# Reordered tail of the unit list, earlier low-part work, and a split last output block with finer layer-norm statistics

A Trainium2 kernel in raw Bass, reviewed for correctness before it was run.

## The reference

~~~python
import jax, jax.numpy as jnp
from jax import lax
import numpy as np
D_MODEL = 1024
BATCH = 1
SEQ = 1024
DEPTH = 1
DEC_BATCH = 8
DEC_SEQ = 16
PAST_LEN = 1024
CHUNK = 64
D_MIX = D_MODEL
D_ATTN = D_MIX // 2
D_POOL = D_MIX - D_ATTN
HEAD_DIM = 64
N_Q_HEADS = D_ATTN // HEAD_DIM
N_KV_HEADS = 2
Q_PER_KV = N_Q_HEADS // N_KV_HEADS
D_KV = N_KV_HEADS * HEAD_DIM
WINDOW = 128
WIN_CHUNKS = WINDOW // CHUNK
ROPE_THETA = 10000.0
POOL_WINDOWS = (2, 4, 8, 16)
N_POOL_GROUPS = len(POOL_WINDOWS)
POOL_GROUP = D_POOL // N_POOL_GROUPS
POOL_HIST = max(POOL_WINDOWS) - 1
D_IN = D_ATTN + 2 * D_KV + D_ATTN + D_POOL + D_POOL
LN_EPS = 1e-5
DN_ALPHA = (2 * DEPTH) ** 0.25
DN_BETA = (8 * DEPTH) ** -0.25
NEG_INF = -1e30
kernel_name = "hybrid_swa_sink_pool_streaming_step"
def _layer_norm(x):
    xf = x.astype(jnp.float32)
    mu = jnp.mean(xf, axis=-1, keepdims=True)
    var = jnp.mean(jnp.square(xf - mu), axis=-1, keepdims=True)
    return (xf - mu) * lax.rsqrt(var + LN_EPS)
def _rope(t, pos):
    half = HEAD_DIM // 2
    inv = ROPE_THETA ** (-jnp.arange(half, dtype=jnp.float32) / half)
    ang = pos.astype(jnp.float32)[:, None] * inv[None, :]
    cos = jnp.cos(ang)[None, :, None, :]
    sin = jnp.sin(ang)[None, :, None, :]
    tf = t.astype(jnp.float32)
    t1, t2 = tf[..., :half], tf[..., half:]
    return jnp.concatenate([t1 * cos - t2 * sin, t2 * cos + t1 * sin], axis=-1).astype(t.dtype)
def _front(x, c, pos, w_ada, b_ada, w_in):
    B, L, _ = x.shape
    mod = jax.nn.silu(c) @ w_ada + b_ada
    shift, scale, gate = jnp.split(mod, 3, axis=-1)
    h = (_layer_norm(x) * (1.0 + scale[:, None, :].astype(jnp.float32))
         + shift[:, None, :].astype(jnp.float32)).astype(x.dtype)
    proj = h @ w_in
    cuts = np.cumsum([D_ATTN, D_KV, D_KV, D_ATTN, D_POOL])
    q, k, v, g_attn, u, g_pool = jnp.split(proj, cuts, axis=-1)
    q = _rope(q.reshape(B, L, N_Q_HEADS, HEAD_DIM), pos)
    k = _rope(k.reshape(B, L, N_KV_HEADS, HEAD_DIM), pos)
    v = v.reshape(B, L, N_KV_HEADS, HEAD_DIM)
    return q, k, v, g_attn, u, g_pool, gate
def _sink_attention(q, k, v, q_pos, k_pos, sinks):
    B, N, Lq = q.shape[:3]
    qg = q.reshape(B, N, Lq, N_KV_HEADS, Q_PER_KV, HEAD_DIM)
    s = jnp.einsum('bnqhgd,bnkhd->bnhgqk', qg, k).astype(jnp.float32) * (HEAD_DIM ** -0.5)
    dc = (q_pos // CHUNK)[:, :, None] - (k_pos // CHUNK)[:, None, :]
    mask = (k_pos[:, None, :] >= 0) & (dc >= 0) & (dc <= WIN_CHUNKS)
    s = jnp.where(mask[None, :, None, None], s, NEG_INF)
    sk = sinks.astype(jnp.float32).reshape(N_KV_HEADS, Q_PER_KV)[None, None, :, :, None, None]
    m = jnp.maximum(jnp.max(s, axis=-1, keepdims=True), sk)
    p = jnp.exp(s - m)
    p = (p / (jnp.sum(p, axis=-1, keepdims=True) + jnp.exp(sk - m))).astype(v.dtype)
    o = jnp.einsum('bnhgqk,bnkhd->bnqhgd', p, v)
    return o.reshape(B, N, Lq, D_ATTN)
def _attn_prompt(q, k, v, sinks):
    B, T = q.shape[:2]
    n_c = T // CHUNK
    qb = q.reshape(B, n_c, CHUNK, N_Q_HEADS, HEAD_DIM)
    def band(t):
        tb = t.reshape(B, n_c, CHUNK, N_KV_HEADS, HEAD_DIM)
        tp = jnp.pad(tb, ((0, 0), (WIN_CHUNKS, 0), (0, 0), (0, 0), (0, 0)))
        return jnp.concatenate([tp[:, j:j + n_c] for j in range(WIN_CHUNKS + 1)], axis=2)
    kp = jnp.arange(-WIN_CHUNKS * CHUNK, T, dtype=jnp.int32).reshape(n_c + WIN_CHUNKS, CHUNK)
    k_pos = jnp.concatenate([kp[j:j + n_c] for j in range(WIN_CHUNKS + 1)], axis=1)
    q_pos = jnp.arange(T, dtype=jnp.int32).reshape(n_c, CHUNK)
    o = _sink_attention(qb, band(k), band(v), q_pos, k_pos, sinks)
    return o.reshape(B, T, D_ATTN)
def _attn_sample(q, k_all, v_all, q_pos, k_pos, sinks):
    o = _sink_attention(q[:, None], k_all[:, None], v_all[:, None], q_pos[None], k_pos[None], sinks)
    return o[:, 0]
def _pool_mix(u, hist, pos0, w_pool, pool_scale):
    B, L, _ = u.shape
    P = hist.shape[1]
    ue = jnp.concatenate([hist, u], axis=1).astype(jnp.float32)
    cs = jnp.pad(jnp.cumsum(ue, axis=1), ((0, 0), (1, 0), (0, 0)))
    pos = pos0 + jnp.arange(L, dtype=jnp.int32)
    outs = []
    for g, w in enumerate(POOL_WINDOWS):
        sl = slice(g * POOL_GROUP, (g + 1) * POOL_GROUP)
        s = cs[:, P + 1:P + 1 + L, sl] - cs[:, P + 1 - w:P + 1 - w + L, sl]
        cnt = jnp.minimum(pos + 1, w).astype(jnp.float32)
        outs.append(s / cnt[None, :, None])
    d = (jnp.concatenate(outs, axis=-1) - u.astype(jnp.float32)).reshape(B, L, N_POOL_GROUPS, POOL_GROUP)
    z = jnp.einsum('blgc,gcd->blgd', d, w_pool.astype(jnp.float32)).reshape(B, L, D_POOL)
    return (z * pool_scale.astype(jnp.float32)).astype(u.dtype)
def _back(x, o_attn, g_attn, o_pool, g_pool, gate, w_out, ln_g, ln_b):
    mixed = jnp.concatenate([o_attn * jax.nn.silu(g_attn), o_pool * jax.nn.silu(g_pool)], axis=-1)
    y = mixed @ w_out
    r = DN_ALPHA * x + gate[:, None, :] * y
    return (_layer_norm(r) * ln_g.astype(jnp.float32) + ln_b.astype(jnp.float32)).astype(x.dtype)
def setup_inputs(seed: int = 0) -> dict:
    key = jax.random.key(seed)
    ks = jax.random.split(key, 16)
    f32 = jnp.float32
    rows = min(WINDOW, PAST_LEN)
    nrm = lambda k, s, sc: jax.random.normal(k, s, f32) * sc
    w_in = nrm(ks[7], (DEPTH, D_MODEL, D_IN), D_MODEL ** -0.5)
    v0 = D_ATTN + D_KV
    w_in = w_in.at[:, :, v0:v0 + D_KV].multiply(DN_BETA)
    return {
        "x_prompt": nrm(ks[0], (BATCH, SEQ, D_MODEL), 1.0),
        "x_sample": nrm(ks[1], (DEC_BATCH, DEC_SEQ, D_MODEL), 1.0),
        "cache_k": nrm(ks[2], (DEPTH, DEC_BATCH, rows, N_KV_HEADS, HEAD_DIM), 1.0),
        "cache_v": nrm(ks[3], (DEPTH, DEC_BATCH, rows, N_KV_HEADS, HEAD_DIM), DN_BETA),
        "state_pool": nrm(ks[4], (DEPTH, DEC_BATCH, POOL_HIST, D_POOL), 1.0),
        "c_prompt": nrm(ks[5], (BATCH, D_MODEL), 1.0),
        "c_sample": nrm(ks[6], (DEC_BATCH, D_MODEL), 1.0),
        "w_ada": nrm(ks[8], (DEPTH, D_MODEL, 3 * D_MODEL), 0.5 * D_MODEL ** -0.5),
        "b_ada": nrm(ks[9], (DEPTH, 3 * D_MODEL), 0.02),
        "w_in": w_in,
        "attn_sinks": nrm(ks[10], (DEPTH, N_Q_HEADS), 0.5),
        "w_pool": nrm(ks[11], (DEPTH, N_POOL_GROUPS, POOL_GROUP, POOL_GROUP), POOL_GROUP ** -0.5),
        "pool_scale": 1.0 + nrm(ks[12], (DEPTH, D_POOL), 0.1),
        "w_out": nrm(ks[13], (DEPTH, D_MIX, D_MODEL), DN_BETA * D_MIX ** -0.5),
        "ln_g": 1.0 + nrm(ks[14], (DEPTH, D_MODEL), 0.05),
        "ln_b": nrm(ks[15], (DEPTH, D_MODEL), 0.02),
    }
def reference(x_prompt, x_sample, cache_k, cache_v, state_pool, c_prompt, c_sample,
              w_ada, b_ada, w_in, attn_sinks, w_pool, pool_scale, w_out, ln_g, ln_b):
    T = x_prompt.shape[1]
    L = x_sample.shape[1]
    rows = cache_k.shape[2]
    pos_p = jnp.arange(T, dtype=jnp.int32)
    pos_s = PAST_LEN + jnp.arange(L, dtype=jnp.int32)
    k_pos_s = jnp.concatenate([jnp.arange(PAST_LEN - rows, PAST_LEN, dtype=jnp.int32), pos_s])
    yp, ys = x_prompt, x_sample
    nkp, nvp, nup, nks, nvs, nus = [], [], [], [], [], []
    for l in range(DEPTH):
        q, k, v, ga, u, gp, gate = _front(yp, c_prompt, pos_p, w_ada[l], b_ada[l], w_in[l])
        o_a = _attn_prompt(q, k, v, attn_sinks[l])
        hist0 = jnp.zeros((yp.shape[0], POOL_HIST, D_POOL), u.dtype)
        o_p = _pool_mix(u, hist0, 0, w_pool[l], pool_scale[l])
        yp = _back(yp, o_a, ga, o_p, gp, gate, w_out[l], ln_g[l], ln_b[l])
        nkp.append(k[:, -WINDOW:])
        nvp.append(v[:, -WINDOW:])
        nup.append(u[:, -POOL_HIST:])
        q, k, v, ga, u, gp, gate = _front(ys, c_sample, pos_s, w_ada[l], b_ada[l], w_in[l])
        k_all = jnp.concatenate([cache_k[l].astype(k.dtype), k], axis=1)
        v_all = jnp.concatenate([cache_v[l].astype(v.dtype), v], axis=1)
        o_a = _attn_sample(q, k_all, v_all, pos_s, k_pos_s, attn_sinks[l])
        hist = state_pool[l].astype(u.dtype)
        o_p = _pool_mix(u, hist, PAST_LEN, w_pool[l], pool_scale[l])
        ys = _back(ys, o_a, ga, o_p, gp, gate, w_out[l], ln_g[l], ln_b[l])
        nks.append(k_all[:, -rows:])
        nvs.append(v_all[:, -rows:])
        nus.append(jnp.concatenate([hist, u], axis=1)[:, -POOL_HIST:])
    return (yp, ys, jnp.stack(nkp), jnp.stack(nvp), jnp.stack(nup),
            jnp.stack(nks), jnp.stack(nvs), jnp.stack(nus))
_drawn_inputs = setup_inputs
def setup_inputs(seed=0):
    import zlib
    import numpy as np
    out = dict(_drawn_inputs(seed))
    spreads = {}
    factors = {'state_pool': 5.01, 'attn_sinks': 8.0, 'pool_scale': 8.0, 'ln_b': 2.869}
    for name, (base, spread) in spreads.items():
        noise = np.random.default_rng([zlib.crc32(name.encode()), seed]).standard_normal(out[name].shape)
        drawn = base * np.exp(spread * noise) if base else spread * noise
        out[name] = __import__('jax').numpy.asarray(drawn.astype(out[name].dtype))
    for name, factor in factors.items():
        out[name] = (out[name] * factor).astype(out[name].dtype)
    return out
~~~

## The kernel before

This version passed the check below.

Parts that the change does not touch are left out, as marked.

~~~python
import concourse.bass as bass
from concourse import mybir
import numpy as np
F32 = mybir.dt.float32
F32R = mybir.dt.float32r
ALU = mybir.AluOpType
ACT = mybir.ActivationFunctionType
AX = mybir.AxisListType
P = 128
D = 1024
SEQ = 1024
NSEQ = 8
LS = 16
TOK = SEQ + NSEQ * LS
KT = D // P
TILES = TOK // P
NCH = 3
CW = TOK // NCH
PW2 = SEQ - 2 * CW
HD = 64
QB = 64
NQ = 16
WIN = 128
HIST = 15
NSP = NSEQ // 2
NSTEP = NQ + NSP
ALPHA = float(2.0 ** 0.25)
EPS = 1e-5
SCALE = HD ** -0.5
UE = HIST + SEQ
UW = UE + NSEQ * (HIST + LS)
UB = (UW + 7) // 8 * 8
ADA = [0, 2, 1, 3, 4, 5]
K_BLK, V_BLK = 0, 1
GA_BLK = [2, 3, 4, 5]
Q_BLK = [6, 7, 8, 9]
GROUPS = [3, 2, 1, 0]
U_BLK = [10 + 2 * GROUPS.index(g) for g in range(4)]
GP_BLK = [11 + 2 * GROUPS.index(g) for g in range(4)]
NBLK = 18
RAW = 4
XS = 6
KVS = 4
def unit_list():
    units = []
    for c in range(NCH):
        units += [("k", 0, c), ("v", 0, c)]
    units += [("ga", j, c) for j in range(4) for c in range(NCH)]
    units += [("q", j, c) for j in range(4) for c in range(NCH)]
    for s, g in enumerate(GROUPS):
        for c in range(NCH):
            units.append(("u", g, c))
            if s and c == 0:
                units.append(("z", GROUPS[s - 1], 0))
            if s and c == 1:
                units += [("z", GROUPS[s - 1], 1), ("z", GROUPS[s - 1], 2)]
        units += [("gp", g, c) for c in range(NCH - 1)]
        if s == 3:
            units += [("r", row, half) for row in range(2) for half in range(2)]
            units += [("z", g, 0), ("z", g, 1)]
        units.append(("gp", g, NCH - 1))
    units.append(("z", GROUPS[3], NCH - 1))
    return units
UNITS = unit_list()
NU = len(UNITS)
BLOCK_OF = {"k": [K_BLK], "v": [V_BLK], "ga": GA_BLK, "q": Q_BLK, "u": U_BLK, "gp": GP_BLK}
def block_of(n):
    kind, j, _ = UNITS[n]
    return BLOCK_OF[kind][j] if kind in BLOCK_OF else None
LAST_UNIT = {block_of(n): n for n in range(NU) if block_of(n) is not None}
FIRST_UNIT = {block_of(n): n for n in reversed(range(NU)) if block_of(n) is not None}
LAST_PROJ = max(LAST_UNIT.values())
FREED_BY_ACT = ("v", "u", "r")
def freed_count(n):
    act = UNITS[n][0] in FREED_BY_ACT
    return act, sum((UNITS[m][0] in FREED_BY_ACT) == act for m in range(n + 1))
def count(kinds, n):
    return sum(UNITS[m][0] in kinds for m in range(n + 1))
def unit_index(kind, j, c):
    return UNITS.index((kind, j, c))
GATES = [n for n in range(NU) if UNITS[n][0] in ("ga", "gp")]
PLACES = [n for n in range(28, LAST_PROJ) if block_of(n) is not None] + [NU - 1] + [NU + m for m in range(1, 2 * TILES)]
SLOTS = {PLACES[4 * s // 3]: [s] for s in range(NSTEP + 2)}
H_ORDER = [(c, g) for pair in ((0, 1), (2, 3)) for c in range(2) for g in pair] + [(2, g) for g in range(4)]
POOL_LOW = [(c, g) for c, g in H_ORDER if g % 2]
EARLY = 3
def low_count(c, g):
    return sum((x in POOL_LOW) == ((c, g) in POOL_LOW) for x in H_ORDER[:H_ORDER.index((c, g)) + 1])
def keys_of(i):
    if i >= NQ:
        return WIN, LS
    nk = min(i + 1, 3) * QB
    return min(nk, WIN), max(nk - WIN, 0)
def packed(i):
    return 3 <= i < NQ
POOL_WO = (3,)
def wo_low_count(k):
    same = sum((x in POOL_WO) == (k in POOL_WO) for x in range(k + 1))
    return NBLK + same if k in POOL_WO else same
def seconds(i):
    return sum(keys_of(s)[1] > 0 for s in range(i + 1))
def hybrid_step(nc, x_all, cT_d, bT_d, w_ada, w_in, w_out, w_pool, pscale_d, sinkp_d, sinks_d, kcT, vc, kc_tail, vc_tail,
                histT, ln_g, ln_b, ident_d, sel_d, ebc_d, brow_d, cos_d, sin_d,
                y_out, kT_out, vT_out, upT_out, usT_out, kcT_out, vc_out):
    top = [nc.sbuf_base + 31 & ~31]
    def place(name, shape, dt=F32, at=None):
        size = 4
        for s in shape[1:]:
            size *= s
        if at is None:
            at = top[0]
            top[0] = (at + size + 31) & ~31
        return nc.alloc_sbuf_tensor_at(name, shape, dt, offset=at)
    def region(size):
        at = top[0]
        top[0] = (at + size + 31) & ~31
# ... lines 117 to 167 left out
    part = place("part", [P, 2, 512])
    wp = place("wp", [P, 4, P])
    vnew = place("vnew", [LS, NSEQ, P])
    ident = place("ident", [P, P])
    sel = place("sel", [P, 9])
    ebc = place("ebc", [P, 2, P])
    cT = place("cT", [P, KT, 9])
    thc = place("thc", [P, KT, 9])
    cpad = place("cpad", [P, KT, 32])
    bT = place("bT", [P, 24])
    shT = place("shT", [P, KT, 9])
    s1T = place("s1T", [P, KT, 9])
    psc = place("psc", [P, 4])
    psc2 = place("psc2", [P, 4])
    nsp = place("nsp", [P, 4])
    nss = place("nss", [P, 2])
    skp = place("skp", [P, 4])
    sks = place("sks", [P, 2])
    bnst = place("bnst", [P, 2, 12])
    mv = place("mv", [P, 2, 2])
    veps = place("veps", [P, 2 * TILES])
    nmu = place("nmu", [P, 2 * TILES])
    rstd = place("rstd", [P, 2 * TILES])
    nmr = place("nmr", [P, 2 * TILES])
    mhalf = place("mhalf", [P, 1])
    mxs = place("mxs", [P, 2, 4])
    negm = place("negm", [P, 2, 4])
    sdl = place("sdl", [P, 2, 4])
    es = place("es", [P, 2, 4])
    rs = place("rs", [P, 2, 4])
    den = place("den", [P, 2, 4])
    rden = place("rden", [P, 2, 4])
    invc = place("invc", [P, HIST])
    fix = place("fix", [P, HIST])
    proj_ps = nc.alloc_psum_tensor("proj_ps", [P, 3, 512], F32)
    s_ps = nc.alloc_psum_tensor("s_ps", [P, 2, 512], F32)
    t_ps = nc.alloc_psum_tensor("t_ps", [P, 2, 512], F32)
    o_ps = nc.alloc_psum_tensor("o_ps", [P, 512], F32)
# ... lines 206 to 232 left out
    with block as block:
        @block.sync
        def _(sp):
# ... lines 236 to 244 left out
            def load_w(b):
                if b >= RAW:
                    sp.wait_ge(whi_done, b - RAW + 1)
                    sp.wait_ge(wlo_done, b - RAW + 1)
                sp.dma_start(w_raw[:, b % RAW], w_in[b]).then_inc(ld_w[b % RAW], 16)
            def load_w_out(k):
                b = NBLK + k
                sp.wait_ge(whi_done, b - RAW + 1)
                if k < RAW:
                    sp.wait_ge(wlo_done, b - RAW + 1)
                else:
                    sp.wait_ge(wlo_done if k - RAW in POOL_WO else wlo_v, wo_low_count(k - RAW))
                sp.dma_start(wo_raw[:, b % RAW], w_out[k]).then_inc(ld_w[b % RAW], 16)
            def load_kv(p):
# ... lines 259 to 263 left out
            def load_history(s):
                if s == 0:
                    sp.wait_ge(rope_done, 15)
                else:
                    sp.wait_ge(d_done, s)
                    sp.wait_ge(st_u, 32 * s)
                sp.dma_start(samples_u()[:, :, 0:HIST], histT[GROUPS[s]]).then_inc(ld_hist, 16)
            def store_u(s):
                g = GROUPS[s]
                sp.wait_ge(act_free, freed_count(unit_index("u", g, NCH - 1))[1])
                sp.dma_start(upT_out[g], uext[:, UE - HIST:UE]).then_inc(st_u, 16)
                sp.dma_start(usT_out[g], samples_u()[:, :, LS:HIST + LS]).then_inc(st_u, 16)
# ... lines 276 to 312 left out
            load_w(8)
            sp.wait_ge(rope_done, NCH)
            sp.dma_start(kT_out, kT[:, SEQ - WIN:TOK]).then_inc(st_k, 16)
            sp.wait_ge(act_free, NCH)
            sp.dma_start(vT_out, vT[:, SEQ - WIN:TOK]).then_inc(st_v, 16)
            sp.dma_start(kcT_out, kc_tail).then_inc(st_misc, 16)
# ... lines 319 to 342 left out
            for k in range(RAW, KT):
                load_w_out(k)
            sp.wait_ge(unit_done, LAST_PROJ + 1)
            sp.dma_start(lnG[:], ln_g.to_broadcast([P, D])).then_inc(ld_ln, 16)
            sp.dma_start(lnB[:], ln_b.to_broadcast([P, D])).then_inc(ld_ln, 16)
            sp.wait_ge(whi_done, NBLK + KT)
            sp.wait_ge(wlo_v, KT - len(POOL_WO))
            sp.wait_ge(wlo_done, NBLK + len(POOL_WO))
            for t in range(TILES):
                if t >= 2:
                    sp.wait_ge(r_done, 2 * (t - 1))
                sp.dma_start(xf[:, t % 2, :], x_all[t]).then_inc(ld_xf[t % 2], 16)
                if t >= 1:
                    sp.wait_ge(yb_done, t)
                    sp.dma_start(y_out[t - 1], yr[:, (t - 1) % 2, :]).then_inc(st_y[(t - 1) % 2], 16)
            last = TILES - 1
            for half in range(2):
# ... lines 360 to 369 left out
        def _(pe):
            def ada(a, slices=range(KT)):
# ... lines 372 to 380 left out
                if a == 4:
                    pe.wait_ge(act_free, freed_count(EARLY)[1])
                for k in slices:
                    if a < 4 and k % (KT // 2) == 0:
# ... lines 385 to 406 left out
            def wait_bank(n):
                if n == EARLY:
                    pe.wait_ge(ada_evac, 3)
                elif n >= 3:
                    act, v = freed_count(n - 3 if n != EARLY + 3 else 0)
                    pe.wait_ge(act_free if act else dve_free, v)
            def unit(n, slices=range(KT)):
                kind, j, c = UNITS[n]
# ... lines 415 to 417 left out
                if kind == "z":
                    pe.wait_ge(d_done, GROUPS.index(j) + 1)
                    pe.wait_ge(ld_small, 80)
                    dd = sB if j % 2 == 0 else sA
# ... lines 422 to 425 left out
                else:
                    b = block_of(n)
                    w = b % 2
                    if n == FIRST_UNIT[b] and slices[0] == 0:
                        pe.wait_ge(whi_done, b + 1)
                        pe.wait_ge(wlo_done, b + 1)
                    if kind == "k":
                        for k in slices:
# ... lines 434 to 449 left out
            def v_transposes(m):
                pe.wait_ge(vte_done, m - 1) if m >= 2 else pe.wait_ge(xte_hi if m else xte_lo, TILES)
                if m == 0:
                    pe.wait_ge(act_free, NCH)
                for i in range(4):
                    if m < 4:
# ... lines 456 to 462 left out
            def scores(i):
                pe.wait_ge(rope_done, NCH + 3 * NCH + min(QB * i // CW, NCH - 1) + 1)
                if i == 0:
                    pe.wait_ge(ada_evac, 6)
# ... lines 467 to 508 left out
            def values(i):
# ... lines 510 to 536 left out
                        if k2:
                            mm = pe.matmul(o, Vc[0:QB, i, d], PT2[0:QB, 256 * kv:256 * (kv + 1)], start=False, stop=True,
                                           tile_position=(0, HD * kv))
                    else:
                        sp_ = i - NQ
                        for e in range(2):
                            o = o_ps[d, HD * e:HD * (e + 1)]
                            w = slice(P * kv + HD * e, P * kv + HD * (e + 1))
                            pe.matmul(o, Vs[:, sp_, e, d], PT1[:, w], start=True, stop=False, tile_position=(0, HD * kv))
                            mm = pe.matmul(o, vnew[0:LS, 2 * sp_ + e, d], PT2[0:LS, w], start=False, stop=True, tile_position=(0, HD * kv))
                mm.then_inc(pv_done, 1)
            def slot(i):
                if 0 <= i - 2 < NSTEP:
                    values(i - 2)
                if 0 <= i - 1 < NSTEP:
                    p_transposes(i - 1)
                if i < NSTEP:
                    scores(i)
            def output_half(t, halves, k):
                for half in halves:
                    o = proj_ps[:, (NU + 2 * t + half) % 3, :]
                    w = slice(512 * half, 512 * (half + 1))
                    pe.matmul(o, m_hi[:, t % 2, k, :], wo_hi[:, k, w], start=(k == 0), stop=False)
                    pe.matmul(o, m_hi[:, t % 2, k, :], wo_lo[:, k, w], start=False, stop=False)
                    mm = pe.matmul(o, m_lo[:, t % 2, k, :], wo_hi[:, k, w], start=False, stop=(k == KT - 1))
                    if k == KT - 1:
                        mm.then_inc(y_done, 1)
            low, high = range(KT // 2), range(KT // 2, KT)
            ada(0)
            x_transpose(0)
            x_transpose(1)
            ada(1, low)
            x_transpose(2)
            ada(1, high)
            select(0)
            select(1)
            unit(0, low)
            x_transpose(3)
            unit(1, low)
            x_transpose(4)
# ... lines 577 to 579 left out
            select(2)
            ada(3, low)
            unit(2, low)
            ada(3, high)
            x_transpose(7)
            select(3)
            x_transpose(8)
            unit(3, low)
            for n in range(4):
                unit(n, high)
            after = {6: [(v_transposes, 0), (v_transposes, 1)], 7: [(ada, 4), (v_transposes, 2), (v_transposes, 3)],
                     8: [(v_transposes, 4), (v_transposes, 5)], 11: [(ada, 5)]}
            for n in range(4, NU):
                unit(n)
                for f, a in after.get(n, []):
                    f(a)
                for i in SLOTS.get(n, []):
                    slot(i)
            for t in range(TILES):
                pe.wait_ge(mhi_done, t + 1)
                if t == 0:
                    pe.wait_ge(mlo_v, 1)
                    wait_bank(NU)
                    wait_bank(NU + 1)
                    for k in range(KT):
                        pe.wait_ge(whi_done, NBLK + k + 1)
                        pe.wait_ge(wlo_done if k in POOL_WO else wlo_v, wo_low_count(k))
                        output_half(0, (0, 1), k)
                    for i in SLOTS.get(NU, []) + SLOTS.get(NU + 1, []):
                        slot(i)
                    continue
                pe.wait_ge(mlo_p, t)
                for half in range(2):
                    m = 2 * t + half
                    if m < 3:
                        wait_bank(NU + m)
                    else:
                        pe.wait_ge(g_done, m - 2)
                    for k in range(KT):
                        output_half(t, (half,), k)
                    for i in SLOTS.get(NU + m, []):
                        slot(i)
        @block.scalar
        def _(act):
            def normalise(t):
                act.wait_ge(rstd_done, t + 1)
                act.activation(xs[:, t % XS, :], xs[:, t % XS, :], ACT.Identity, bias=nmr[:, t:t + 1], scale=rstd[:, t:t + 1]).then_inc(xn_done, 1)
            def evac_ada(a):
                act.wait_ge(ada_done, a + 1)
                if a >= 2:
                    act.wait_ge(sel_done, min(a - 1, 4))
                act.activation(part[:, a % 2, :], s_ps[:, a % 2, :], ACT.Identity, scale=0.5).then_inc(ada_evac, 1)
            def evac_xt(t):
                if 3 <= t < 6:
                    act.wait_ge(xt_done, 2 * t + 1)
                    act.activation(xnT[:, 0:4, P * t:P * (t + 1)], t_ps[:, 0, :].rearrange("p (k t) -> p k t", t=P), ACT.Copy).then_inc(xte_lo, 1)
                act.wait_ge(xt_done, 2 * t + 2)
                act.activation(xnT[:, 4:8, P * t:P * (t + 1)], t_ps[:, 1, :].rearrange("p (k t) -> p k t", t=P), ACT.Copy).then_inc(xte_hi, 1)
            def h_high(c, groups=range(4)):
                for g in groups:
                    act.wait_ge(hx_done, H_ORDER.index((c, g)) + 1)
                    act.activation(h_hi[:, 2 * g:2 * g + 2, cols(c)], xnT[:, 2 * g:2 * g + 2, cols(c)], ACT.Copy).then_inc(hhi_done, 1)
            def w_high(b):
                act.wait_ge(ld_w[b % RAW], 16 * (b // RAW + 1))
                if b >= 2:
                    act.wait_ge(unit_done, LAST_UNIT[b - 2] + 1)
                act.activation(w_hi[:, b % 2], w_raw[:, b % RAW], ACT.Copy).then_inc(whi_done, 1)
            def evac_unit(n):
                kind, j, c = UNITS[n]
# ... lines 649 to 652 left out
                if kind == "v":
                    act.activation(vT[:, cols(c)], src, ACT.Copy).then_inc(act_free, 1)
                elif kind in ("ga", "gp"):
                    i = GATES.index(n)
                    if i >= 2:
                        act.wait_ge(dve_free, freed_count(GATES[i - 2])[1])
                    act.activation(th[:, i % 2, :], src, ACT.Tanh, scale=0.5).then_inc(th_done, 1)
                elif kind == "u":
# ... lines 661 to 667 left out
                    if c < 2:
                        act.activation(uext[:, HIST + CW * c:HIST + CW * (c + 1)], src, ACT.Copy).then_inc(act_free, 1)
                    else:
                        act.activation(uext[:, HIST + 2 * CW:UE], src[:, 0:PW2], ACT.Copy)
                        act.activation(uext[:, UE:UW].rearrange("p (s t) -> p s t", t=HIST + LS)[:, :, HIST:],
                                       src[:, PW2:CW].rearrange("p (s t) -> p s t", t=LS), ACT.Copy).then_inc(act_free, 1)
                else:
                    if j == 0 and c == 0:
                        act.wait_ge(d_done, 4)
                        act.wait_ge(st_u, 32 * 4)
                    act.activation(gateB[:, j, 512 * c:512 * (c + 1)], proj_ps[:, n % 3, :], ACT.Copy).then_inc(act_free, 1)
            def slot(i):
                if 0 <= i - 1 < NSTEP:
                    k1, _ = keys_of(i - 1)
# ... lines 682 to 700 left out
            def wo_high(k):
                i = NBLK + k
                act.wait_ge(ld_w[i % RAW], 16 * (i // RAW + 1))
                act.activation(wo_hi[:, k, :], wo_raw[:, i % RAW, :], ACT.Copy).then_inc(whi_done, 1)
            def mixed_high(t):
                act.wait_ge(mix_done, 2 * t + 2 if t < TILES - 1 else NSTEP)
                act.wait_ge(dve_free, freed_count(unit_index("z", GROUPS[3], t // 3))[1])
                if t >= 2:
                    act.wait_ge(y_done, 2 * (t - 1))
                act.activation(m_hi[:, t % 2], mixed[:, :, P * t:P * (t + 1)], ACT.Copy).then_inc(mhi_done, 1)
            act.wait_ge(ld_c, 16)
            act.activation(thc[:], cT[:], ACT.Tanh, scale=0.5).then_inc(thc_done, 1)
# ... lines 713 to 741 left out
            h_high(2)
            evac_unit(3)
            w_high(2)
            evac_unit(5)
            w_high(3)
            after = {7: 4, 11: 5}
            for n in range(6, NU):
                b = block_of(n)
                evac_unit(n)
                if n in after:
                    evac_ada(after[n])
                if n == NU - 1:
                    for k in range(1, 4):
                        wo_high(k)
                for i in SLOTS.get(n, []):
                    slot(i)
                if b is not None and LAST_UNIT[b] == n and b + 2 < NBLK:
                    w_high(b + 2)
                if UNITS[n] == ("z", GROUPS[3], 1):
                    mixed_high(0)
                if n == LAST_PROJ:
                    wo_high(0)
            for k in range(4, KT):
                wo_high(k)
            mixed_high(1)
            for m in range(2 * TILES):
                if m % 2 == 0 and 2 <= m // 2 + 1 < TILES:
                    mixed_high(m // 2 + 1)
                for i in SLOTS.get(NU + m, []):
                    slot(i)
        @block.vector
        def _(dve):
            steps = [0]
            def link(ins):
                steps[0] += 1
                ins.then_inc(dve_step, 1)
                dve.wait_ge(dve_step, steps[0])
            def stats(t, src):
                b = t % 2
                dve.bn_stats(bnst[:, b, 0:6], src[:, 0:512])
                link(dve.bn_stats(bnst[:, b, 6:12], src[:, 512:1024]))
                mean_var(t)
            def mean_var(t):
                b = t % 2
                link(dve.bn_aggr(mv[:, b, :], bnst[:, b, :]))
                dve.tensor_scalar(nmu[:, t:t + 1], mv[:, b, 0:1], -1.0, None, ALU.mult)
                dve.tensor_scalar(veps[:, t:t + 1], mv[:, b, 1:2], EPS, None, ALU.add).then_inc(stats_done, 1)
            def x_stats(t):
                dve.wait_ge(ld_x[t % XS], 16 * (t // XS + 1))
                stats(t, xs[:, t % XS, :])
            def w_low(b):
                dve.wait_ge(whi_done, b + 1)
                dve.tensor_tensor(w_lo[:, b % 2], w_raw[:, b % RAW], w_hi[:, b % 2].bitcast(F32), ALU.subtract).then_inc(wlo_done, 1)
            def evac_xt(t):
                dve.wait_ge(xt_done, 2 * t + 1)
                dve.tensor_copy(xnT[:, 0:4, P * t:P * (t + 1)], t_ps[:, 0, :].rearrange("p (k t) -> p k t", t=P)).then_inc(xte_lo, 1)
            def modulation(a):
                dve.wait_ge(sel_done, a + 1)
                if a == 0:
                    dve.wait_ge(ld_id, 48)
                ci = ADA[a]
                dst = shT if ci < 2 else s1T
                k0 = 4 * (ci % 2)
                dve.scalar_tensor_tensor(dst[:, k0:k0 + 4, :], o_ps[:, 0:36].rearrange("p (k s) -> p k s", s=9), 0.0 if ci < 2 else 1.0,
                                         bT[:, 4 * ci:4 * ci + 4].unsqueeze(2).to_broadcast([P, 4, 9]), ALU.add, ALU.add).then_inc(mod_done, 1)
            def h_ops(c, groups=range(4)):
                dve.wait_ge(mod_done, groups[-1] + 1)
# ... lines 809 to 812 left out
                for g in groups:
# ... lines 814 to 816 left out
                    if c < 2:
                        last.then_inc(hx_done, 1)
                if c == 2:
                    link(last)
            def h_samples(half):
                dve.wait_ge(xte_hi, TILES)
                dve.wait_ge(xte_lo, TILES)
                ks = slice(KT // 2 * half, KT // 2 * (half + 1))
                v = xnT[:, ks, SEQ:TOK].rearrange("p k (s t) -> p k s t", t=LS)
                link(dve.tensor_tensor(v, v, s1T[:, ks, 1:9].unsqueeze(3).to_broadcast([P, KT // 2, NSEQ, LS]), ALU.mult))
                dve.tensor_tensor(v, v, shT[:, ks, 1:9].unsqueeze(3).to_broadcast([P, KT // 2, NSEQ, LS]), ALU.add).then_inc(hx_done, 2)
            def h_low(c, groups):
                for g in groups:
# ... lines 830 to 832 left out
            def evac_unit(n):
# ... lines 834 to 837 left out
                if kind in ("k", "q"):
# ... lines 839 to 845 left out
                    dve.stream_shuffle(rt1[:, r, :], src, [(m + 16) % 32 for m in range(32)])
                    dve.tensor_tensor(rt2[:, r, :], src, cosT[:, cols(c)], ALU.mult).then_inc(dve_free, 1)
                    dve.wait_ge(dve_free, freed_count(n)[1])
                    link(dve.tensor_tensor(rt1[:, r, :], rt1[:, r, :], sinT[:, cols(c)], ALU.mult))
                    if kind == "k":
                        dve.tensor_tensor(kT[:, cols(c)], rt1[:, r, :], rt2[:, r, :], ALU.add).then_inc(rope_done, 1)
                        return
                    pw = CW if c < 2 else PW2
# ... lines 854 to 856 left out
                    if c == 2:
                        a, b = (x[:, r, pw:CW].rearrange("p (s t) -> p s t", t=LS) for x in (rt1, rt2))
                        last = dve.tensor_tensor(qS[:, :, j, :], a, b, ALU.add)
                    last.then_inc(rope_done, 1)
                elif kind in ("ga", "gp"):
                    i = count(("ga", "gp"), n) - 1
                    dve.wait_ge(th_done, i + 1)
                    if n == FIRST_UNIT[GA_BLK[0]]:
                        dve.wait_ge(hlo_p, len(POOL_LOW))
                        dve.wait_ge(hhi_done, 12)
                    dst = mixed[:, j if kind == "ga" else 4 + j, cols(c)]
                    dve.scalar_tensor_tensor(dst, th[:, i % 2, :], 1.0, src, ALU.add, ALU.mult).then_inc(dve_free, 1)
                else:
                    dve.wait_ge(unit_done, n + 1)
                    dve.wait_ge(dve_free, freed_count(unit_index("gp", j, c))[1])
                    dst = mixed[:, 4 + j, cols(c)]
                    dve.scalar_tensor_tensor(dst, src, psc2[:, j:j + 1], dst, ALU.mult, ALU.mult).then_inc(dve_free, 1)
            def pool_mean(g):
                w = 2 << g
                s, d = (sA, sB) if g % 2 == 0 else (sB, sA)
                dve.wait_ge(sum_done, GROUPS.index(g) + 1)
                link(dve.tensor_tensor(fix[:, 0:w - 1], s[:, HIST:HIST + w - 1], invc[:, 0:w - 1], ALU.mult))
                dve.scalar_tensor_tensor(d[:, w - 1:SEQ], s[:, HIST + w - 1:UE], 1.0 / w, uext[:, HIST + w - 1:UE], ALU.mult, ALU.subtract)
# ... lines 880 to 882 left out
                dve.scalar_tensor_tensor(d[:, SEQ:TOK].rearrange("p (s t) -> p s t", t=LS), samples(s), 1.0 / w, samples(uext),
                                         ALU.mult, ALU.subtract).then_inc(d_done, 1)
            def evac_v(m):
                dve.wait_ge(vt_done, m + 1)
# ... lines 887 to 894 left out
            def mix(i):
                dve.wait_ge(pv_done, i + 1)
                if i < NQ:
                    g = mixed[:, 0:4, QB * i:QB * (i + 1)]
                    dve.scalar_tensor_tensor(g, o_ps[:, 0:256].rearrange("p (j t) -> p j t", t=QB), 0.5, g, ALU.mult, ALU.mult).then_inc(mix_done, 1)
                else:
                    for e in range(2):
                        t0 = SEQ + LS * (2 * (i - NQ) + e)
                        g = mixed[:, 0:4, t0:t0 + LS]
                        last = dve.scalar_tensor_tensor(g, o_ps[:, HD * e:HD * (e + 1)].rearrange("p (j t) -> p j t", t=LS), 0.5, g, ALU.mult, ALU.mult)
                    last.then_inc(mix_done, 1)
            def slot(i):
                if 0 <= i - 2 < NSTEP:
                    mix(i - 2)
# ... lines 909 to 917 left out
                if i < NSTEP:
# ... lines 919 to 934 left out
                    p = Pb[:, b, 0:nj, 0:nk]
                    dve.tensor_tensor(p, p, rden[:, b, 0:nj].unsqueeze(2).to_broadcast([P, nj, nk]), ALU.mult).then_inc(p_done, 1)
            def wo_low(k):
                dve.wait_ge(whi_done, NBLK + k + 1)
                dve.tensor_tensor(wo_lo[:, k, :], wo_raw[:, (NBLK + k) % RAW, :], wo_hi[:, k, :].bitcast(F32), ALU.subtract).then_inc(wlo_v, 1)
            link(dve.memset(cpad[:], 0.0))
            dve.memset(mhalf[:], -0.5).then_inc(consts_v, 1)
            dve.wait_ge(thc_done, 1)
            dve.scalar_tensor_tensor(cpad[:, :, 0:9], thc[:], 1.0, cT[:], ALU.add, ALU.mult).then_inc(c_done, 1)
            for m in range(HIST):
                last = dve.memset(invc[:, m:m + 1], 1.0 / (m + 1))
# ... lines 946 to 978 left out
            evac_unit(0)
            h_low(2, (0,))
            h_low(2, (2,))
            evac_unit(2)
            evac_unit(4)
            after = {6: [0, 1], 7: [2, 3], 8: [4, 5]}
            for n in range(6, NU):
                if n == 9:
                    dve.wait_ge(ld_small, 16 * 5)
                    dve.tensor_scalar(psc2[:], psc[:], 0.5, None, ALU.mult)
                    dve.tensor_scalar(nsp[:], skp[:], -1.0, None, ALU.mult)
                    link(dve.tensor_scalar(nss[:], sks[:], -1.0, None, ALU.mult))
                kind, j, c = UNITS[n]
                evac_unit(n)
                if kind == "gp" and c == (NCH - 1 if j != GROUPS[3] else 0):
                    pool_mean(j)
                for m in after.get(n, []):
                    evac_v(m)
                if UNITS[n] == ("z", GROUPS[3], 1):
                    dve.wait_ge(mhi_done, 1)
                    dve.tensor_tensor(m_lo[:, 0], mixed[:, :, 0:P], m_hi[:, 0].bitcast(F32), ALU.subtract).then_inc(mlo_v, 1)
                if n == NU - 1:
                    for k in range(3):
                        wo_low(k)
                for i in SLOTS.get(n, []):
                    slot(i)
            for k in range(4, KT):
                wo_low(k)
            for t in range(TILES):
                row = 0 if t < TILES - 1 else 1
                for half in range(2):
                    m = 2 * t + half
                    w = slice(512 * half, 512 * (half + 1))
                    r = yr[:, t % 2, w]
                    dve.wait_ge(y_done, m + 1)
                    if m == 0:
                        dve.wait_ge(act_free, freed_count(unit_index("r", 1, 1))[1])
                        dve.wait_ge(whi_done, NBLK + KT)
                        dve.wait_ge(wlo_done, NBLK + len(POOL_WO))
                    if t >= 2 and half == 0:
                        dve.wait_ge(st_y[t % 2], 16 * (t // 2))
                    dve.tensor_tensor(r, proj_ps[:, (NU + m) % 3, :], gateB[:, row, w], ALU.mult).then_inc(g_done, 1)
                    dve.wait_ge(g_done, m + 1)
                    dve.wait_ge(ld_xf[t % 2], 16 * (t // 2 + 1))
                    dve.scalar_tensor_tensor(r, xf[:, t % 2, w], ALPHA, r, ALU.mult, ALU.add).then_inc(r_done, 1)
                    dve.wait_ge(r_done, m + 1)
                    last = dve.bn_stats(bnst[:, (TILES + t) % 2, 6 * half:6 * half + 6], r)
                    if half:
                        link(last)
                        mean_var(TILES + t)
                        dve.wait_ge(stats_done, TILES + t + 1)
                        if t == 0:
                            dve.wait_ge(ld_ln, 32)
                        r = yr[:, t % 2, :]
                        link(dve.scalar_tensor_tensor(r, r, nmu[:, TILES + t:TILES + t + 1], lnG[:], ALU.add, ALU.mult))
                        dve.wait_ge(rstd_done, TILES + t + 1)
                        for w in [slice(0, D)] if t < TILES - 1 else [slice(0, 512), slice(512, D)]:
                            dve.scalar_tensor_tensor(r[:, w], r[:, w], rstd[:, TILES + t:TILES + t + 1], lnB[:, w], ALU.mult, ALU.add).then_inc(yb_done, 1)
                    for i in SLOTS.get(NU + m, []):
                        slot(i)
        @block.gpsimd
        def _(pool):
            steps = [0]
            def link(ins):
                steps[0] += 1
                ins.then_inc(pool_step, 1)
                pool.wait_ge(pool_step, steps[0])
            def inv_std(t):
                pool.wait_ge(stats_done, t + 1)
                power = pool.tensor_tensor(rstd[:, t:t + 1], veps[:, t:t + 1], mhalf[:], ALU.pow)
                if t < TILES:
                    link(power)
                    power = pool.tensor_tensor(nmr[:, t:t + 1], nmu[:, t:t + 1], rstd[:, t:t + 1], ALU.mult)
                power.then_inc(rstd_done, 1)
            def w_low(b):
                pool.wait_ge(whi_done, b + 1)
                pool.tensor_tensor(w_lo[:, b % 2], w_raw[:, b % RAW], w_hi[:, b % 2].bitcast(F32), ALU.subtract).then_inc(wlo_done, 1)
            def h_low(c, groups=(1, 3)):
                for g in groups:
# ... lines 1058 to 1060 left out
            def window_sums(s, part):
                g = GROUPS[s]
                if s == 0 and part == 0:
                    pool.wait_ge(rope_done, 15)
                    link(pool.memset(uext[:, 0:HIST], 0.0))
                pool.wait_ge(act_free, freed_count(unit_index("u", g, 1 + part))[1])
                if part:
                    pool.wait_ge(ld_hist, 16 * (s + 1))
                elif s:
                    pool.wait_ge(unit_done, unit_index("z", GROUPS[s - 1], NCH - 1) + 1)
                src, lag = uext, 1
                for m in range(g + 1):
# ... lines 1073 to 1105 left out
            for k in POOL_WO:
                pool.wait_ge(whi_done, NBLK + k + 1)
                pool.tensor_tensor(wo_lo[:, k, :], wo_raw[:, (NBLK + k) % RAW, :], wo_hi[:, k, :].bitcast(F32), ALU.subtract).then_inc(wlo_done, 1)
            for t in range(TILES):
                if t + 1 < TILES:
                    pool.wait_ge(mhi_done, t + 2)
                    pool.tensor_tensor(m_lo[:, (t + 1) % 2], mixed[:, :, P * (t + 1):P * (t + 2)], m_hi[:, (t + 1) % 2].bitcast(F32),
                                       ALU.subtract).then_inc(mlo_p, 1)
                inv_std(TILES + t)
def head_dims():
# ... lines 1116 to 1125 left out
def tables():
    pos = np.concatenate([np.arange(SEQ), np.tile(1024 + np.arange(LS), NSEQ)]).astype(np.float32)
# ... lines 1128 to 1145 left out
def kernel(x_prompt, x_sample, cache_k, cache_v, state_pool, c_prompt, c_sample, w_ada, b_ada, w_in, attn_sinks, w_pool,
# ... lines 1147 to 1149 left out
    A = np.asarray
# ... lines 1151 to 1157 left out
    arrays = {
# ... lines 1159 to 1167 left out
        "sinks_d": np.tile(np.repeat(sinks.reshape(2, 4).T, LS, axis=0), (2, 1)),
# ... lines 1169 to 1185 left out
    args = {n: nc.dram_tensor(n, a.shape, mybir.dt.from_np(a.dtype), kind="ExternalInput").ap() for n, a in arrays.items()}
    args.update({n: nc.dram_tensor(n, s, F32, kind="ExternalOutput").ap() for n, s in outs.items()})
# ... lines 1188 to 1200 left out
~~~

## The change

The change shortens the kernel's tail. The last projection unit moves ahead of one more of the final pool-mix units, so splitting the output weights into high and low parts can start sooner and is spread over the last Vector iterations. The output projection is driven from a table, `OUTPUTS`, whose last 512-column block is cut into two of 256. The closing Vector work on the final tile is then shorter, with its statistics taken in four pieces instead of two.

~~~diff
--- before.py
+++ after.py
@@ -56,11 +56,11 @@
                 units += [("z", GROUPS[s - 1], 1), ("z", GROUPS[s - 1], 2)]
         units += [("gp", g, c) for c in range(NCH - 1)]
         if s == 3:
             units += [("r", row, half) for row in range(2) for half in range(2)]
-            units += [("z", g, 0), ("z", g, 1)]
+            units.append(("z", g, 0))
         units.append(("gp", g, NCH - 1))
-    units.append(("z", GROUPS[3], NCH - 1))
+    units += [("z", GROUPS[3], c) for c in range(1, NCH)]
     return units
 UNITS = unit_list()
 NU = len(UNITS)
 BLOCK_OF = {"k": [K_BLK], "v": [V_BLK], "ga": GA_BLK, "q": Q_BLK, "u": U_BLK, "gp": GP_BLK}
@@ -92,8 +92,10 @@
     nk = min(i + 1, 3) * QB
     return min(nk, WIN), max(nk - WIN, 0)
 def packed(i):
     return 3 <= i < NQ
+OUTPUTS = [(t, 512 * half, 512) for t in range(TILES) for half in range(2)]
+OUTPUTS[-1:] = [(TILES - 1, 512, 256), (TILES - 1, 768, 256)]
 POOL_WO = (3,)
 def wo_low_count(k):
     same = sum((x in POOL_WO) == (k in POOL_WO) for x in range(k + 1))
     return NBLK + same if k in POOL_WO else same
@@ -182,9 +184,9 @@
     nsp = place("nsp", [P, 4])
     nss = place("nss", [P, 2])
     skp = place("skp", [P, 4])
     sks = place("sks", [P, 2])
-    bnst = place("bnst", [P, 2, 12])
+    bnst = place("bnst", [P, 2, 24])
     mv = place("mv", [P, 2, 2])
     veps = place("veps", [P, 2 * TILES])
     nmu = place("nmu", [P, 2 * TILES])
     rstd = place("rstd", [P, 2 * TILES])
@@ -551,12 +553,13 @@
                 if 0 <= i - 1 < NSTEP:
                     p_transposes(i - 1)
                 if i < NSTEP:
                     scores(i)
-            def output_half(t, halves, k):
-                for half in halves:
-                    o = proj_ps[:, (NU + 2 * t + half) % 3, :]
-                    w = slice(512 * half, 512 * (half + 1))
+            def output(ms, k):
+                for m in ms:
+                    t, w0, n = OUTPUTS[m]
+                    o = proj_ps[:, (NU + m) % 3, 0:n]
+                    w = slice(w0, w0 + n)
                     pe.matmul(o, m_hi[:, t % 2, k, :], wo_hi[:, k, w], start=(k == 0), stop=False)
                     pe.matmul(o, m_hi[:, t % 2, k, :], wo_lo[:, k, w], start=False, stop=False)
                     mm = pe.matmul(o, m_lo[:, t % 2, k, :], wo_hi[:, k, w], start=False, stop=(k == KT - 1))
                     if k == KT - 1:
@@ -594,32 +597,31 @@
                 for f, a in after.get(n, []):
                     f(a)
                 for i in SLOTS.get(n, []):
                     slot(i)
-            for t in range(TILES):
-                pe.wait_ge(mhi_done, t + 1)
-                if t == 0:
-                    pe.wait_ge(mlo_v, 1)
-                    wait_bank(NU)
-                    wait_bank(NU + 1)
-                    for k in range(KT):
-                        pe.wait_ge(whi_done, NBLK + k + 1)
-                        pe.wait_ge(wlo_done if k in POOL_WO else wlo_v, wo_low_count(k))
-                        output_half(0, (0, 1), k)
-                    for i in SLOTS.get(NU, []) + SLOTS.get(NU + 1, []):
-                        slot(i)
-                    continue
-                pe.wait_ge(mlo_p, t)
-                for half in range(2):
-                    m = 2 * t + half
-                    if m < 3:
-                        wait_bank(NU + m)
-                    else:
-                        pe.wait_ge(g_done, m - 2)
-                    for k in range(KT):
-                        output_half(t, (half,), k)
-                    for i in SLOTS.get(NU + m, []):
-                        slot(i)
+            pe.wait_ge(mhi_done, 1)
+            pe.wait_ge(mlo_v, 1)
+            wait_bank(NU)
+            wait_bank(NU + 1)
+            for k in range(KT):
+                pe.wait_ge(whi_done, NBLK + k + 1)
+                pe.wait_ge(wlo_done if k in POOL_WO else wlo_v, wo_low_count(k))
+                output((0, 1), k)
+            for i in SLOTS.get(NU + 1, []):
+                slot(i)
+            for m in range(2, len(OUTPUTS)):
+                t = OUTPUTS[m][0]
+                if OUTPUTS[m][1] == 0:
+                    pe.wait_ge(mhi_done, t + 1)
+                    pe.wait_ge(mlo_p, t)
+                if m < 3:
+                    wait_bank(NU + m)
+                else:
+                    pe.wait_ge(g_done, m - 2)
+                for k in range(KT):
+                    output((m,), k)
+                for i in SLOTS.get(NU + m, []):
+                    slot(i)
         @block.scalar
         def _(act):
             def normalise(t):
                 act.wait_ge(rstd_done, t + 1)
@@ -756,9 +758,9 @@
                 for i in SLOTS.get(n, []):
                     slot(i)
                 if b is not None and LAST_UNIT[b] == n and b + 2 < NBLK:
                     w_high(b + 2)
-                if UNITS[n] == ("z", GROUPS[3], 1):
+                if UNITS[n] == ("z", GROUPS[3], 0):
                     mixed_high(0)
                 if n == LAST_PROJ:
                     wo_high(0)
             for k in range(4, KT):
@@ -780,11 +782,11 @@
                 b = t % 2
                 dve.bn_stats(bnst[:, b, 0:6], src[:, 0:512])
                 link(dve.bn_stats(bnst[:, b, 6:12], src[:, 512:1024]))
                 mean_var(t)
-            def mean_var(t):
+            def mean_var(t, pieces=2):
                 b = t % 2
-                link(dve.bn_aggr(mv[:, b, :], bnst[:, b, :]))
+                link(dve.bn_aggr(mv[:, b, :], bnst[:, b, 0:6 * pieces]))
                 dve.tensor_scalar(nmu[:, t:t + 1], mv[:, b, 0:1], -1.0, None, ALU.mult)
                 dve.tensor_scalar(veps[:, t:t + 1], mv[:, b, 1:2], EPS, None, ALU.add).then_inc(stats_done, 1)
             def x_stats(t):
                 dve.wait_ge(ld_x[t % XS], 16 * (t // XS + 1))
@@ -993,50 +995,49 @@
                 if kind == "gp" and c == (NCH - 1 if j != GROUPS[3] else 0):
                     pool_mean(j)
                 for m in after.get(n, []):
                     evac_v(m)
-                if UNITS[n] == ("z", GROUPS[3], 1):
+                if UNITS[n] == ("z", GROUPS[3], 0):
                     dve.wait_ge(mhi_done, 1)
                     dve.tensor_tensor(m_lo[:, 0], mixed[:, :, 0:P], m_hi[:, 0].bitcast(F32), ALU.subtract).then_inc(mlo_v, 1)
-                if n == NU - 1:
-                    for k in range(3):
-                        wo_low(k)
+                if n >= LAST_PROJ:
+                    wo_low(n - LAST_PROJ)
                 for i in SLOTS.get(n, []):
                     slot(i)
             for k in range(4, KT):
                 wo_low(k)
-            for t in range(TILES):
+            for m, (t, w0, n) in enumerate(OUTPUTS):
                 row = 0 if t < TILES - 1 else 1
-                for half in range(2):
-                    m = 2 * t + half
-                    w = slice(512 * half, 512 * (half + 1))
-                    r = yr[:, t % 2, w]
-                    dve.wait_ge(y_done, m + 1)
-                    if m == 0:
-                        dve.wait_ge(act_free, freed_count(unit_index("r", 1, 1))[1])
-                        dve.wait_ge(whi_done, NBLK + KT)
-                        dve.wait_ge(wlo_done, NBLK + len(POOL_WO))
-                    if t >= 2 and half == 0:
-                        dve.wait_ge(st_y[t % 2], 16 * (t // 2))
-                    dve.tensor_tensor(r, proj_ps[:, (NU + m) % 3, :], gateB[:, row, w], ALU.mult).then_inc(g_done, 1)
-                    dve.wait_ge(g_done, m + 1)
-                    dve.wait_ge(ld_xf[t % 2], 16 * (t // 2 + 1))
-                    dve.scalar_tensor_tensor(r, xf[:, t % 2, w], ALPHA, r, ALU.mult, ALU.add).then_inc(r_done, 1)
-                    dve.wait_ge(r_done, m + 1)
-                    last = dve.bn_stats(bnst[:, (TILES + t) % 2, 6 * half:6 * half + 6], r)
-                    if half:
-                        link(last)
-                        mean_var(TILES + t)
-                        dve.wait_ge(stats_done, TILES + t + 1)
-                        if t == 0:
-                            dve.wait_ge(ld_ln, 32)
-                        r = yr[:, t % 2, :]
-                        link(dve.scalar_tensor_tensor(r, r, nmu[:, TILES + t:TILES + t + 1], lnG[:], ALU.add, ALU.mult))
-                        dve.wait_ge(rstd_done, TILES + t + 1)
-                        for w in [slice(0, D)] if t < TILES - 1 else [slice(0, 512), slice(512, D)]:
-                            dve.scalar_tensor_tensor(r[:, w], r[:, w], rstd[:, TILES + t:TILES + t + 1], lnB[:, w], ALU.mult, ALU.add).then_inc(yb_done, 1)
-                    for i in SLOTS.get(NU + m, []):
-                        slot(i)
+                w = slice(w0, w0 + n)
+                r = yr[:, t % 2, w]
+                dve.wait_ge(y_done, m + 1)
+                if m == 0:
+                    dve.wait_ge(act_free, freed_count(unit_index("r", 1, 1))[1])
+                    dve.wait_ge(whi_done, NBLK + KT)
+                    dve.wait_ge(wlo_done, NBLK + len(POOL_WO))
+                if t >= 2 and w0 == 0:
+                    dve.wait_ge(st_y[t % 2], 16 * (t // 2))
+                dve.tensor_tensor(r, proj_ps[:, (NU + m) % 3, 0:n], gateB[:, row, w], ALU.mult).then_inc(g_done, 1)
+                dve.wait_ge(g_done, m + 1)
+                dve.wait_ge(ld_xf[t % 2], 16 * (t // 2 + 1))
+                dve.scalar_tensor_tensor(r, xf[:, t % 2, w], ALPHA, r, ALU.mult, ALU.add).then_inc(r_done, 1)
+                dve.wait_ge(r_done, m + 1)
+                size = 512 if t < TILES - 1 else 256
+                for c in range(w0 // size, (w0 + n) // size):
+                    last = dve.bn_stats(bnst[:, (TILES + t) % 2, 6 * c:6 * c + 6], yr[:, t % 2, size * c:size * (c + 1)])
+                if w0 + n == D:
+                    link(last)
+                    mean_var(TILES + t, D // size)
+                    dve.wait_ge(stats_done, TILES + t + 1)
+                    if t == 0:
+                        dve.wait_ge(ld_ln, 32)
+                    r = yr[:, t % 2, :]
+                    link(dve.scalar_tensor_tensor(r, r, nmu[:, TILES + t:TILES + t + 1], lnG[:], ALU.add, ALU.mult))
+                    dve.wait_ge(rstd_done, TILES + t + 1)
+                    for w in [slice(0, D)] if t < TILES - 1 else [slice(0, 512), slice(512, D)]:
+                        dve.scalar_tensor_tensor(r[:, w], r[:, w], rstd[:, TILES + t:TILES + t + 1], lnB[:, w], ALU.mult, ALU.add).then_inc(yb_done, 1)
+                for i in SLOTS.get(NU + m, []):
+                    slot(i)
         @block.gpsimd
         def _(pool):
             steps = [0]
             def link(ins):
~~~

## The check

The check is the build for the chip, then a run in the instruction-level simulator with its race detector on. The run must end, and the outputs must be finite and agree with the reference within bounds. The ways it can end:

A. it passes
B. a data race: two accesses to the same memory (SBUF, PSUM or DRAM) that nothing orders, a PSUM bank conflict among them
C. a semaphore race: a wait that different increments can meet, or an increment or clear that is not ordered with a wait and can change what the wait sees
D. deadlock or hang: instructions wait on each other for ever, whether the build finds the cycle, the simulator stops, or the run times out
E. NaN or inf turns up in an output or on the way
F. wrong values: finite, but they differ from the reference by more than the check allows
G. a read of memory that was never written or still holds another tile's data, or an access out of bounds
H. the build refuses the kernel: no space, an operand or instruction that the hardware rules do not allow, or a check of the builder such as low-precision accumulation
I. the chip stops the program with an error

## The review, before the run

**Unit order.** The tail was z(0,0)=66, z(0,1)=67, gp(0,2)=68, z(0,2)=69. It is now z(0,0)=66, gp(0,2)=67, z(0,1)=68, z(0,2)=69. NU stays 70 and LAST_PROJ falls from 68 to 67. `PLACES` keeps the same 25 projection units, since index 67 was a z before. Slots 18 to 21 therefore still sit at 61, 69, NU+1 and NU+3. `SLOTS.get(NU)` is empty, so dropping it loses nothing.

**PSUM banks in the tail.**
- Units 67, 68 and 69 wait for units 64 (`act_free`), 65 (`act_free`) and 66 (`dve_free`).
- Outputs 0, 1 and 2 wait for 67, 68 and 69, all freed by Vector in program order.
- For gp(0,2), Vector's `dve_free` follows `th_done`, so it also covers ScalarE's read.
- Output m ≥ 3 waits `g_done >= m - 2`, the read of m-3. The new m=18 uses bank 88%3=1, last used by m=15, and waits for 16. m=17 uses bank 0 and waits for 15, which covers m=14.

**Counts.** `OUTPUTS` has 19 entries. `y_done`, `g_done` and `r_done` each rise once per entry, against Vector waits of m+1. Outside waits only look at earlier tiles: `y_done` up to 14 in `mixed_high(8)` and `r_done` up to 14 for the xf load. Those entries are unchanged. `yb_done` still rises once per tile and twice for the last. `wlo_v` still counts k = 0,1,2,4..7, in the order that `wo_low_count` assumes.

**Deadlock.** This deserves the most care, because Vector now waits on `wo_high` earlier in the unit loop.
- At n=67, `wo_low(0)` needs `whi_done` 19. ScalarE gives it at its n=67, after unit 67.
- At n=68, `wo_low(1)` needs 20, which ScalarE gives only at `n == NU - 1`. ScalarE has no evacuation for z units, and those `wo_high` calls come before `slot(19)`, so it gets there without Vector's 68.
- Loads of `w_out` 0..3 need block counts of at most 18 on `whi_done` and `wlo_done`. Loads 4..6 need `wlo_v` 1..3 from Vector's n=67..69.
- At n=66 ScalarE waits for z(0,0), and Vector then waits `mhi_done` 1 after that evacuation. No cycle appears.

**Reuse of memory.** `wo_hi` and `wo_lo` appear to lie over the h buffers. `wo_high(0)` follows ScalarE's wait for unit 67, and Vector's `wo_low` follows `whi_done`, so gp(0,2) has finished reading. The lnG and lnB loads wait for `LAST_PROJ + 1`, still the last projection. Units z(0,1) and z(0,2) read sB and wp after that point; z(0,2) already did. `m_lo[:, 0]` is written one unit earlier, and the only read it newly passes is z(0,1)'s. The hidden layout is the least certain point here, together with room for 96 more bytes of `bnst`.

**mixed.** `mixed_high(t)` looks up z(0,t//3) through `freed_count`, so it follows the new order. z(0,c) waits for gp(0,c), which still precedes it for every c.

**Statistics.** On the last tile, size is 256. m=16 writes pieces 0 and 1, m=17 piece 2, m=18 piece 3. `bn_aggr` reads columns 0:24, all written, with equal counts. Other tiles write pieces 0 and 1 and read 0:12, and `x_stats` keeps the default of 2. The bnst half is (9+8)%2=1 in both the writes and `mean_var`. The previous aggregate on that half was linked, so the overwrite is ordered. Each `bn_stats` follows `r_done >= m + 1`.

**Shapes.** The 256-wide matmuls write `proj_ps[..., 0:n]`. `gateB`, `xf` and `yr` use the same w. Each accumulation group has a bank to itself, so `start` clears nothing live.

The place that deserves the least trust is `if n >= LAST_PROJ: wo_low(n - LAST_PROJ)`, for its cross-engine waits and its earlier writes.

Chances: A 88%, B 4%, C 1%, D 3%, E 0.5%, F 1%, G 0.5%, H 1.5%, I 0.5%.

Forecast: A.

## The result

The version passed the check.

## Which parts matter

Each of these was run through the same check:

- the change without its part at lines 60 to 62 (from `units += [("z", g, 0), ("z", g, 1)]`) of the kernel before: read memory that it had not written, or went out of bounds ("RuntimeError: Attempt to read data for sbuf tensor wo_lo_52 (id: 9) accessed memory that's potentially conflicting with /   - h_lo_50 (line 115, ")
- the change without its part at lines 997 to 1038 (from `if UNITS[n] == ("z", GROUPS[3], 1):`) of the kernel before: gave wrong values ("output 0 (1, 1024, 1024): relative error 1.269e-06 (under 2e-2 is asked for); farthest at (0, 937, 74): -2.188527822494507 for -2.1885039806365967 / output 1 (8, 16, 1024): relative error 3.600e-01 (under 2e-2 is asked for); farthest at (5, 1, 818): 0.3703799545764923 for -5.245365142822266 / output 2 (1, 1, 128, 2, 64): relative error 6.524e-07 (under 2e-2 is asked for); farthest at (0, 0, 102, 0, 22): -2.5735249519348145 for -2.573519706726074")

## Why

**The low-part work after the unit loop.** `if n >= LAST_PROJ:` / `wo_low(n - LAST_PROJ)` runs once for each unit from `LAST_PROJ` to `NU - 1`. The loop after it starts at `range(4, KT)`, and k = 3 belongs to Pool through `POOL_WO`. So exactly three trips must exist. With the new unit list, gp(0,2) is 67, z(0,1) is 68, z(0,2) is 69 and `NU` is 70, which gives k = 0, 1 and 2.

The first ablation keeps the old list, where gp(0,2) is 68. Only two trips remain, so `wo_low(2)` is never called. At k = 2 PE's `wlo_v` wait for 3 is then met by `wo_low(4)`, since a semaphore counts increments and not slices. PE reads `wo_lo[:, 2, :]`, which was never written. The tool names wo_lo bytes that conflict with `h_lo_50`, which fits that read. The run also shows that `wo_lo` lies over `h_lo`.

**Earlier waits of Vector on ScalarE.** Vector at n = 67 waits for the `whi_done` of `wo_high(0)`. ScalarE issues that call in its own n = 67 trip, after `evac_unit(67)`. Its earlier `mixed_high(0)` needs `mix_done` 2, which Vector gives by `slot(3)` at unit 32, and Vector's z(0,0), which Vector evacuates before its own `mhi_done` wait. At n = 68 Vector needs `wo_high(1)`, which ScalarE issues at `n == NU - 1`, ahead of `slot(19)`. On these waits no waiter stands behind its own holder. A move of those `wo_high` calls behind `slot(19)` would have to be checked again (not run).

**Early tile 0.** The mixed data of tile 0 lies in columns 0 to 127, inside chunk 0 of width `CW` = 384. z(0,0) is therefore the last unit that changes it, and both `mixed_high(0)` and `m_lo[:, 0]` may move there. For later tiles `mixed_high(t)` finds z(0,t//3) through `unit_index`, so it follows the new order.

**The split last block.** `OUTPUTS` has 19 entries, and 17 and 18 are the two 256-column pieces of tile 8. PE and Vector index the same table, and bank, width, `gateB`, `xf` and `yr` slices all come from it. Entry 17 uses bank 87 % 3 = 0 and entry 18 bank 88 % 3 = 1. PE waits `g_done` for m - 2 = 15 and 16, so Vector has read entries 14 and 15 first.

The second ablation restores the old Vector code. At m = 17 it reads all 512 columns of bank 0, of which PE wrote only 0:256. Columns 256:512 still hold entry 14, a part of tile 7. They enter columns 768:1024 of tile 8, and its row statistics. Of the three outputs printed in the message, only output 1, the sample tile, is outside the bound, farthest at column 818, inside that range. Output 0 was at 1.269e-06. Nothing hung, because `y_done` still reached its counts.

**Statistics.** On tile 8, `size` is 256. Entry 16 writes pieces 0 and 1, entry 17 piece 2 and entry 18 piece 3. `mean_var(TILES + t, D // size)` reads `0:6 * pieces`, that is 24 columns, all written, and `bnst` was widened to 24.

**Not settled.** Neither ablation isolates the earlier `m_lo` write or the finer `bn_stats` pieces. The layout of the other overlapping buffers is in lines left out, so for those only the clean run with the race detector speaks.

## On a chip

The pass says nothing about whether the shorter tail is faster, nor how the chip rounds the split float32r products; nothing shown covers either. The two 256-column groups should not disturb live partial sums, since the Trainium skill's PSUM page says a starting matmul clears the written bits of its whole bank on the quadrants it writes, and of no other bank, and by the code each of these groups has its bank to itself.

## The review in hindsight

The forecast was right. Three steps carried it: counting the tail as 66 to 69, working out the banks for entries 17 and 18 against the `g_done` waits, and following `whi_done` through ScalarE's trips. It chose the line `if n >= LAST_PROJ: wo_low(n - LAST_PROJ)` as least trusted, and in the first ablation one of that line's calls is missing.

One omission is real. The review feared that line "for its cross-engine waits and its earlier writes". The danger the run showed was a missing k: the line is right only while `NU - LAST_PROJ` is 3. The review used that fact when it listed k = 0,1,2,4..7 and n=67..69, but it did not say that the unit list and the loop bound depend on each other.

It also did not say that PE and Vector must be changed together for the 256-column pieces. It checked that they agree, and the second ablation shows what a disagreement costs.

## What to carry to other kernels

When a loop index is derived from a schedule, as in `n - LAST_PROJ`, count how many trips the schedule gives and check that the indices cover every slice. A counting semaphore can be satisfied by the wrong slice's increment, as the first ablation shows.
When a producer's block is split into narrower ones, check that the consumer takes bank, width and destination from the same table. In the second ablation the old consumer met all its waits and read stale PSUM columns, with finite wrong values in the sample tile and none in the other tiles of y.
